# A change to a kernel

A Trainium2 kernel in raw Bass. Each change is traced through the code before it is run; then its result is given, and at the end why.

## The inputs

From the reference program:

~~~python
D_MODEL = 2048
BATCH = 1
SEQ = 128
DEPTH = 2
DEC_BATCH = 1
DEC_SEQ = 128
PAST_LEN = 128
GRID_W = 64
HEAD_DIM = 128
N_Q_HEADS = D_MODEL // HEAD_DIM
N_KV_HEADS = 4
Q_PER_KV = N_Q_HEADS // N_KV_HEADS
ATTN_WIDTH = N_Q_HEADS * HEAD_DIM
KV_WIDTH = N_KV_HEADS * HEAD_DIM
WINDOW = 128
BLOCK = 128
ROPE_BASE = 10000.0
SSD_WIDTH = 2 * D_MODEL
SSD_HEADDIM = 64
N_SSD_HEADS = SSD_WIDTH // SSD_HEADDIM
D_STATE = 128
N_SSD_GROUPS = 8
HEADS_PER_GROUP = N_SSD_HEADS // N_SSD_GROUPS
SSD_CHUNK = 128
D_CONV = 5
BC_WIDTH = N_SSD_GROUPS * D_STATE
CONV_WIDTH = SSD_WIDTH + 2 * BC_WIDTH
EPS = 1e-6
IN_SPLITS = (ATTN_WIDTH, KV_WIDTH, KV_WIDTH, ATTN_WIDTH, CONV_WIDTH, SSD_WIDTH, N_SSD_HEADS, N_SSD_HEADS, D_MODEL, D_MODEL)
IN_WIDTH = 19584
kernel_name = 'bidir_ssd_swa_hybrid_dit_step'
~~~

The reference program's inputs, by name, type and shape:

~~~text
x_prompt: float32 [1, 128, 2048]
x_sample: float32 [1, 128, 2048]
c: float32 [1, 2048]
cache_k: float32 [1, 2, 128, 4, 128]
cache_v: float32 [1, 2, 128, 4, 128]
state_ssm_fwd: float32 [1, 2, 64, 64, 128]
state_ssm_bwd: float32 [1, 2, 64, 64, 128]
c_ctx: float32 [2048]
norm_g: float32 [2, 2048]
w_mod: float32 [2, 2048, 6144]
b_mod: float32 [2, 6144]
w_in: float32 [2, 2048, 19584]
conv_w: float32 [2, 5, 6144]
conv_b: float32 [2, 6144]
attn_sink: float32 [2, 16]
a_log_fwd: float32 [2, 64]
a_log_bwd: float32 [2, 64]
dt_bias_fwd: float32 [2, 64]
dt_bias_bwd: float32 [2, 64]
d_skip: float32 [2, 64]
ssd_norm_g: float32 [2, 4096]
w_pa: float32 [2, 2048, 2048]
w_ps: float32 [2, 4096, 2048]
w_out: float32 [2, 2048, 2048]
final_norm_g: float32 [2048]
~~~

## The kernel

This version passes the check below. Parts that the changes do not touch are left out, as marked.

~~~python
from contextlib import ExitStack
import concourse.bass as bass
from concourse import mybir
F32 = mybir.dt.float32
F32R = mybir.dt.float32r
ACT = mybir.ActivationFunctionType
ALU = mybir.AluOpType
AX_X = mybir.AxisListType.X
P = 128
D_MODEL = 2048
DEPTH = 2
TOK = 128
# ... lines 13 to 20 left out
HG = NH // NG
# ... lines 22 to 25 left out
SCALE = HEAD_DIM ** -0.5
N = 512
KT = D_MODEL // P
# ... lines 29 to 55 left out
SLOTS = 5
RING = 4
MOD_N = 1024
# ... lines 59 to 64 left out
    L, lc = divmod(c, CHUNKS)
# ... lines 66 to 71 left out
    after = {}
# ... lines 73 to 83 left out
def on_dve(m):
    q, kt = divmod(m, KT)
    return q == 11 or (kt % 3 != 2 and kt < 15 if q < 7 else kt % 2 == 0)
# ... lines 87 to 95 left out
    for at, n in counts:
# ... lines 97 to 140 left out
class Chain:
    def __init__(self, eng, sem):
        self.eng, self.sem, self.n = eng, sem, 0
    def link(self, ins):
        ins.then_inc(self.sem, 1)
        self.n += 1
        return self.n
    def wait(self, n=None):
# ... lines 149 to 154 left out
def layout(inputs):
# ... lines 156 to 166 left out
    shift, scale, gate = [w_mod[:, :, i * D_MODEL:(i + 1) * D_MODEL].reshape(DEPTH, D_MODEL, -1, n) for i, n in enumerate((N, N, MOD_N))]
    columns = np.concatenate([np.concatenate([shift, scale], axis=3), gate], axis=2)
    given["w_mod"] = columns.reshape(DEPTH, KT, P, 6, MOD_N).transpose(0, 3, 1, 2, 4)
    both = np.stack([given["state_ssm_fwd"][0], given["state_ssm_bwd"][0]], axis=1)
# ... lines 171 to 173 left out
def build(nc, a, o):
    with ExitStack() as ctx:
# ... lines 176 to 181 left out
        hT_h = sb("hT_h", [P, KT, 256], F32R)
        hT_l = sb("hT_l", [P, KT, 256], F32R)
# ... lines 184 to 200 left out
        def part(n, at=None):
# ... lines 202 to 219 left out
        h32 = [part(1024, 1024 * i) for i in range(4)]
# ... lines 221 to 223 left out
        xT = part(4096, 5376)
# ... lines 225 to 254 left out
        mcol = sb("mcol", [P, 2, 2, KT])
        SA = sb("SA", [P, NQ, NH])
# ... lines 257 to 262 left out
        PM = ctx.enter_context(nc.psum_tensor("PM", [P, 4, 512], F32))
# ... lines 264 to 275 left out
        S = {}
        def s_(name):
            if name not in S:
                S[name] = sem(name)
            return S[name]
# ... lines 281 to 301 left out
        def hi_half(act, c, i, n=N):
# ... lines 303 to 306 left out
            act.activation(w_h[:, k % RING, :, 0:n], half_raw(k, n), ACT.Copy).then_inc(hi_ready, 1)
        def lo_half(dve, c, i, n=N):
            k = K(c, i)
            dve.wait_ge(hi_ready, k + 1)
            dve.tensor_tensor(w_l[:, k % RING, :, 0:n], half_raw(k, n),
                              w_h[:, k % RING, :, 0:n].bitcast(F32), ALU.subtract).then_inc(lo_ready, 1)
        def mm_half(pe, c, i, kind, banks, hi, lo, last=7):
# ... lines 314 to 321 left out
            for kk in range(2):
                kt, wh = 2 * i + kk, w_h[:, k % RING, kk, :]
                if kind == "tok":
                    for s in range(2):
                        tk = slice(s * TOK, (s + 1) * TOK)
                        pe.matmul(tok_out(s), hi[:, kt, tk], wh, start=kt == 0, stop=False, skip_group_check=True)
                        pe.matmul(tok_out(s), lo[:, kt, tk], wh, start=False, stop=False, skip_group_check=True)
                else:
                    for t in range(tiles):
                        cs = slice(t * P, (t + 1) * P)
                        pe.matmul(ch_out(t), wh[:, cs], hi[:, kt], start=kt == 0 and t % 2 == 0, stop=False, skip_group_check=True)
                        pe.matmul(ch_out(t), wh[:, cs], lo[:, kt], start=False, stop=False, skip_group_check=True)
            pe.wait_ge(lo_ready, k + 1)
            for kk in range(2):
                kt, wl = 2 * i + kk, w_l[:, k % RING, kk, :]
                if kind == "tok":
                    for s in range(2):
                        mm = pe.matmul(tok_out(s), hi[:, kt, s * TOK:(s + 1) * TOK], wl, start=False, stop=kt == last_kt,
                                       skip_group_check=True)
                else:
                    for t in range(tiles):
                        mm = pe.matmul(ch_out(t), wl[:, t * P:(t + 1) * P], hi[:, kt], start=False, stop=kt == last_kt,
                                       skip_group_check=True)
            mm.then_inc(w_used, 1)
        def mod_tile(pe, m):
            q, kt = divmod(m, KT)
            first = kt == min(k % KT for k in PE_TILES if k // KT == q)
# ... lines 349 to 360 left out
            for j in range(4):
                mm = pe.matmul(A[32 * j:32 * j + 32, 3, 0:256], cond[:, kt, :], held[:, j * 256:(j + 1) * 256],
                               start=first, stop=kt == KT - 1, skip_group_check=True)
# ... lines 364 to 371 left out
        def tile_add(dve, m):
            q, kt = divmod(m, KT)
# ... lines 374 to 380 left out
            for s in range(2):
                acc, c = mod_sums(q, s), cond[:, kt, s:s + 1]
                if first:
                    ins = dve.tensor_scalar(acc, raw[:, n % SLOTS, :], c, None, ALU.mult)
                else:
                    ins = dve.scalar_tensor_tensor(out=acc, in0=raw[:, n % SLOTS, :], scalar=c, in1=acc, op0=ALU.mult, op1=ALU.add)
            ins.then_inc(mod_added, 1)
# ... lines 388 to 396 left out
        def mod_evac(act, q):
            if q < 4 or q == 10:
                act.wait_ge(mod_used, max(i for i, m in enumerate(PE_TILES) if m // KT == q) + 1)
            else:
                act.wait_ge(s_("mod_summed"), q - 3 - (q == 11))
            act.wait_ge(s_("modsb_read"), q)
            act.activation(modsb[:], A[:, 3, 0:256], ACT.Copy).then_inc(s_("mod_evac"), 1)
        def cols_out(q):
            return A[:, 0, 0:16] if q == 0 else A[:, 3, 256:272] if q < 4 else A[:, 2, 0:16]
        def mod_cols(pe, q):
            pe.wait_ge(s_("mod_evac"), q + 1)
            pe.wait_ge(s_("modsb_read"), q)
            for c in range(2):
                mm = pe.matmul(cols_out(q)[:, c * 8:(c + 1) * 8], modsb[:, c * P:(c + 1) * P], cst[:, K_MOD:K_MOD + 8],
                               start=c == 0, stop=True, skip_group_check=True)
            mm.then_inc(s_("mod_cols"), 1)
        def mod_scale(dve, ch, q, cols_done):
            layer, g = MOD_CHUNKS[q]
            dve.wait_ge(s_("mod_cols"), cols_done)
            ks = slice(4 * g, 4 * g + 4)
            for w in range(2):
                ins = dve.tensor_tensor(mcol[:, :, w, ks].rearrange("p s (j c) -> p c j s", c=2),
                                        cols_out(q).rearrange("p (c w j s) -> p w c j s", c=2, w=2, s=2)[:, w],
                                        modcol[:, layer, w, ks].rearrange("p (j c) -> p c j", c=2)
                                        .unsqueeze(3).to_broadcast([P, 2, 2, 2]), ALU.add)
            ins.then_inc(s_("modsb_read"), 1)
            dve.wait_ge(s_("modsb_read"), q + 1)
            ch.link(dve.scalar_tensor_tensor(out=mcol[:, :, 1, ks], in0=mcol[:, :, 1, ks], scalar=1.0,
# ... lines 425 to 430 stand in the diff
            dve.tensor_tensor(modg[:, half], modsb[:], gbias[:, half], ALU.add).then_inc(s_("modsb_read"), 1)
        def bank_wait(pe, par, use):
            pe.wait_ge(bank_free[par], use + 1)
        def chunk_done(eng, c, n=8):
            eng.wait_ge(w_used, K(c, n - 1) + 1)
        def wait_alone(eng, semaphore, value):
            eng.wait_ge(semaphore, value)
            eng.sem_inc(wait_passed, 1)
        def end_phase(eng):
            eng.drain().then_inc(phase_done[me[0]], 1)
        def after_phase(eng, L, idx):
            for e, semaphore in phase_done.items():
                if e != me[0]:
                    wait_alone(eng, semaphore, L * PHASES + idx + 1)
        def span(start, n):
            return slice(start, start + n) if isinstance(start, int) else bass.ds(start, n)
        def taps(j, tile):
            return chw[:, j * 48 + tile:j * 48 + tile + 1]
        def pair(par):
            return PM[:, 2 * par:2 * par + 2, :]
        def bc_banks(k):
            return (pair(1), pair(0), A[:, 1:3, :], pair(1))[k]
        def psum_sub(banks, t):
# ... lines 454 to 459 stand in the diff
            def load(src):
                n = at[0]
                at[0] += 1
                slot_free(sp, n)
                sp.dma_start(raw[:, n % SLOTS, 0:src.shape[-1]], src).then_inc(raw_loaded[n % SLOTS], DMA)
            def mod_words(m):
                L, col = MOD_CHUNKS[m // KT]
                return a["w_mod"][L, col, m % KT]
            def tile_to_z(m):
                if KT <= m < GROUP_TILES:
                    sp.wait_ge(mod_used, m - Z_SLOTS + 1)
                if FILLERS <= m < FILLERS + 8:
                    chunk_done(sp, PH_PA + 7)
                if m >= FILLERS + 8:
                    sp.wait_ge(mod_used, PE_TILES.index(m - 8) + 1)
                sp.dma_start(Zt[:, z_slot(m), :], mod_words(m)).then_inc(z_loaded[z_slot(m)], DMA)
            def half(L, c, i, w, block):
                load(w[L, block, i])
                k = K(c, i)
                if k in RAW_TILES:
                    load(mod_words(RAW_TILES[k]))
                for m in Z_LOAD.get(k, ()):
                    tile_to_z(m)
            def chunk(L, c, w, block, halves=8):
# ... lines 484 to 513 left out
            for t in range(2):
                cs = slice(768 * t, 768 * (t + 1))
# ... lines 516 to 523 left out
        def _(pe):
# ... lines 525 to 538 left out
                return pe.matmul(out, lhsT, rhs, start=start, stop=stop, skip_group_check=True)
            pe.wait_ge(s_("const_loaded"), DMA)
            pe.wait_ge(s_("c_loaded"), 2 * DMA)
            transpose(A[:, 0, 0:32], rows[0:32, 2]).then_inc(s_("c_T"), 1)
            pe.wait_ge(s_("mod_rows_loaded"), 4 * DMA)
            transpose(A[:, 1, 0:96], rows[0:96, 3]).then_inc(s_("mod_rows_T"), 1)
            end_phase(pe)
            pe.wait_ge(s_("cond_ready"), 1)
            def layer(L, more):
                base, ub = L * CHUNKS, L * USES
                def rows_T():
                    pe.wait_ge(s_("rows_loaded"), (L + 1) * 4 * DMA)
                    if L == 0:
                        pe.wait_ge(s_("modsb_read"), 4)
                    else:
                        pe.wait_ge(s_("mod_evac"), 11)
                    transpose(A[:, 3, 0:120], rows[0:120, 0])
                    transpose(A[:, 3, 120:240], rows[0:120, 1])
                    transpose(A[:, 3, 240:320], rows[0:80, 2]).then_inc(s_("rows_T"), 1)
                def x_T(q):
                    pe.wait_ge(s_("xn_ready"), L * 4 + q + 1)
                    if L == 0 and q == 2:
                        pe.wait_ge(s_("modcol_ready"), 1)
                    if L == 0 and q == 3:
                        pe.wait_ge(s_("xT_copied"), 2)
# ... lines 564 to 570 stand in the diff
                            mm = transpose(x_banks(q)[:, t // 2, (t % 2) * 256 + s * P:(t % 2) * 256 + (s + 1) * P],
                                           src[:, s, (4 * q + t) * P:(4 * q + t + 1) * P])
                    mm.then_inc(s_("xn_T"), 1)
                def dt_T():
                    pe.wait_ge(s_("dt_copied"), L + 1)
                    for s in range(2):
                        mm = transpose(A[:, 0, 256 + s * P:256 + (s + 1) * P], dtT[:, s * P:(s + 1) * P])
                    mm.then_inc(s_("dt_T"), 1)
                if L == 0:
                    for m in range(KT):
                        mod_tile(pe, m)
                        if m in (12, 13, 14):
                            x_T(m - 12)
                    mod_cols(pe, 0)
                    x_T(3)
                    for m in range(KT, KT + AHEAD):
                        mod_tile(pe, m)
                else:
                    gate = FILLERS
                    for m in range(8):
                        mod_tile(pe, gate + m)
                    for q in range(3):
                        x_T(q)
                        if q == 0:
                            for m in range(8, 10):
                                mod_tile(pe, gate + m)
# ... lines 597 to 609 stand in the diff
                        bank_wait(pe, 0, ub + U_BC)
                    mm_half(pe, c, i, "ch" if lc else "dt", bc_banks(lc - 1) if lc else A[:, 0:1, :], hT_h, hT_l)
                    if L == 0:
                        for m in Z_RUN.get(at, ()):
                            mod_tile(pe, m)
                        if at in (4, 12, 20):
                            mod_cols(pe, (4, 12, 20).index(at) + 1)
                    else:
                        if at == 1:
                            x_T(3)
                        if at < 3:
                            for m in range(10 + 2 * at, 12 + 2 * at):
                                mod_tile(pe, gate + m)
                    if at == 23:
                        rows_T()
                    if at == 27:
                        dt_T()
                end_phase(pe)
                end_phase(pe)
                def log_decays():
                    pe.wait_ge(s_("dA_ready"), L + 1)
                    pe.wait_ge(s_("chw_ready"), L + 1)
                    pe.wait_ge(s_("const_cast"), 1)
                    fp32(A[:, 3, 0:256].rearrange("p (d s n) -> p d s n", d=2, s=2)[:, 0], Umat, SA[:, 8:10, :], True)
                    fp32(A[:, 3, 0:256].rearrange("p (d s n) -> p d s n", d=2, s=2)[:, 1], Lmat, SA[:, 10:12, :], False)
# ... lines 635 to 640 left out
                halves(base + PH_BC + 3, "ch", 1, ub + U_BC + 1, hT_h, hT_l, {3: [log_decays]})
# ... lines 642 to 721 left out
                def ssd_body(g, steps):
                    halves(base + PH_SSD + g * 2, "ch", 0, ub + U_SSD + g, hT_h, hT_l, steps)
                    halves(base + PH_SSD + g * 2 + 1, "tok", 1, ub + U_SSD + g, hT_h, hT_l, steps, first=8)
# ... lines 725 to 730 left out
                def ps_body(j, steps):
                    halves(base + PH_PS + j * 3, "tok", 0, ub + U_PS + j, hT_h, hT_l, steps)
# ... lines 733 to 741 left out
                def k_T():
# ... lines 743 to 746 left out
                    for b, src in enumerate((kraw, qt[:, 1], qt[:, 0])):
                        for h in range(N_KV):
                            mm = transpose(A[:, b, h * P:(h + 1) * P], src[:, h * P:(h + 1) * P])
                    mm.then_inc(s_("k_T"), 1)
                halves(base + PH_KV, "tok", 0, ub + U_KV, hT_h, hT_l, {5: [lambda: mod_cols(pe, 6)]} if L == 0 else {})
                halves(base + PH_KV + 1, "tok", 1, ub + U_KV, hT_h, hT_l, {7: [k_T]})
# ... lines 753 to 787 left out
                def q_body(g, steps):
                    st = dict(steps)
                    st[13] = [lambda: q_scores(g)]
                    halves(base + PH_Q + g * 2, "tok", 0, ub + U_Q + g, hT_h, hT_l, st)
                    halves(base + PH_Q + g * 2 + 1, "ch", 1, ub + U_Q + g, hT_h, hT_l, st, first=8)
# ... lines 793 to 807 left out
                def pa_body(j, steps):
                    c = base + PH_PA + j * 2
                    halves(c, "tok", 0, ub + U_PA + j, hT_h, hT_l, steps)
# ... lines 811 to 842 left out
        def _(act):
            me[0] = "act"
            ch = Chain(act, act_chain)
            F = ACT
# ... lines 847 to 855 left out
            act.activation(cond[:, :, 0:2].rearrange("p k s -> p s k"), A[:, 0, 0:32].rearrange("p (s k) -> p s k", s=2), F.Silu)\
                .then_inc(s_("cond_ready"), 1)
            act.wait_ge(s_("mod_rows_T"), 1)
            act.activation(modcol[:].rearrange("p l w k -> p (l w k)"), A[:, 1, 0:96], F.Copy).then_inc(s_("modcol_ready"), 1)
            end_phase(act)
            def squares_x(j, x_chunks):
                act.wait_ge(s_("x_loaded"), 2 * DMA)
                if x_chunks:
                    act.wait_ge(s_("xnew"), x_chunks)
                for s in range(2):
                    if ch.n:
                        ch.wait()
                    ch.link(act.activation(sq_dump, x2[:, s, j * N:(j + 1) * N], F.Square, accum_out=ssx[:, s, j:j + 1]))
                if x_chunks > 4 and j < 3:
                    ch.wait()
                    act.sem_inc(s_("squared"), 1)
                if j == 3:
                    ch.wait()
                    act.sem_inc(s_("ss_ready"), 1)
                    ch.reset()
            def layer(L, more):
                base = L * CHUNKS
                def params():
                    act.wait_ge(s_("rows_T"), L + 1)
                    act.activation(chw[:], A[:, 3, 0:320], F.Copy).then_inc(s_("chw_ready"), 1)
# ... lines 881 to 889 stand in the diff
                        .then_inc(s_("xT_copied"), 1)
                def dt_copy():
                    chunk_done(act, base + PH_DT)
                    act.activation(dtT, A[:, 0, 0:256], F.Copy).then_inc(s_("dt_copied"), 1)
                def dt_exp():
                    act.wait_ge(s_("dt_abs"), L + 1)
                    act.activation(dte, dtd, F.Exp, scale=-1.0).then_inc(s_("dt_exp"), 1)
                def dt_ln():
                    act.wait_ge(s_("dt_u"), L + 1)
                    act.activation(dtv, dtu, F.Ln).then_inc(s_("dt_ln"), 1)
                def center(k):
                    chunk_done(act, base + PH_BC + k)
                    act.wait_ge(s_("chw_ready"), L + 1)
                    act.wait_ge(s_("conv_silu"), L * 12 + k)
                    if L and k == 0:
                        act.wait_ge(s_("x_stored"), L * 8 * DMA)
                    for t in range(4):
                        mm = act.activation(xc[:, t * 256:(t + 1) * 256].rearrange("p (s n) -> p s n", s=2),
                                            psum_sub(bc_banks(k), t), F.Identity,
                                            bias=taps(5, 32 + 4 * k + t), scale=taps(2, 32 + 4 * k + t))
                    mm.then_inc(s_("conv_center"), 1)
                def bc_silu(k):
                    act.wait_ge(s_("conv_done"), L * 12 + k + 1 + ONE)
                    act.activation(BC[:, 4 * k:4 * k + 4, :].rearrange("p t n -> p (t n)"), xc, F.Silu)\
                        .then_inc(s_("conv_silu"), 1)
                def H_hi():
                    act.wait_ge(s_("acsT_done"), L + 1)
                    act.activation(H[:].rearrange("p d s n -> p (d s n)"), A[:, 0, :], F.Copy).then_inc(s_("H_hi"), 1)
# ... lines 918 to 924 left out
                if L == 0:
# ... lines 926 to 933 left out
                    act.activation(sel[:], sel32, F.Copy).then_inc(s_("const_cast"), 1)
# ... lines 935 to 951 left out
                def cb_odd(q):
                    act.wait_ge(s_("cb_done"), L * NG + q + 1)
                    act.activation(BC[:, q, :], A[:, q % 4, 0:256], F.Copy)
                    act.activation(Bt(q), A[:, q % 4, 256:384], F.Copy).then_inc(s_("cb_odd"), 1)
# ... lines 956 to 960 left out
                def xt_evac(q):
# ... lines 962 to 964 left out
                    act.activation(xt[:], PM[:, 2:4, :], F.Copy).then_inc(s_("xt_ready"), 1)
                def exp(q, h):
# ... lines 967 to 971 left out
                    for d in range(2):
                        for s in range(2):
                            ins = act.activation(e[:, d, s, :], A[:, 2 + h % 2, (2 * d + s) * P:(2 * d + s + 1) * P],
                                                 F.Relu, scale=-1.0, bias=SA[:, 2 * d + s, q * HG + h:q * HG + h + 1])
                    ch.link(ins)
                    ch.wait()
                    act.activation(e, e, F.Exp, scale=-1.0).then_inc(s_("exp_done"), 1)
                def y_hi(q):
                    act.wait_ge(s_("yT_done"), L * NG + q + 1)
                    src = A[:, 0:2, :] if q == NG - 1 else PM[:, 2:4, :]
                    for t in range(4):
                        mm = act.activation(yT_h[:, q * 4 + t, :], src[:, t // 2, (t % 2) * 256:(t % 2 + 1) * 256], F.Copy,
                                            scale=chw[:, 288 + q * 4 + t:289 + q * 4 + t])
                    mm.then_inc(s_("y_hi"), 1)
                def stores(q):
                    act.wait_ge(s_("stf_done"), L * NG + q + 1)
                    act.activation(xw[:], A[:, 2:4, :], F.Copy).then_inc(s_("st_stored"), 1)
                def squares(q):
# ... lines 990 to 995 left out
                    act.activation(sm[:, 0, 0:2], ss[:], F.Copy).then_inc(s_("yss_ready"), 1)
# ... lines 997 to 1003 left out
                def conv(g):
# ... lines 1005 to 1009 left out
                    for t in range(4):
                        mm = act.activation(xc[:, t * 256:(t + 1) * 256].rearrange("p (s n) -> p s n", s=2),
                                            psum_sub(pair(0), t), F.Identity,
                                            bias=taps(5, 4 * g + t), scale=taps(2, 4 * g + t))
                    mm.then_inc(s_("conv_center"), 1)
                def silu(g):
                    act.wait_ge(s_("conv_done"), L * 12 + 4 + g + 1)
                    ins = act.activation(xc, xc, F.Silu)
                    ins.then_inc(s_("xc_ready"), 1)
                    act.wait_ge(s_("xc_ready"), L * NG + g + 1)
                    act.sem_inc(s_("conv_silu"), 1)
# ... lines 1021 to 1034 left out
                def sigmoid(c, use):
# ... lines 1036 to 1040 left out
                    act.sem_inc(bank_free[0], 1)
# ... lines 1042 to 1062 left out
                def k_evac():
                    after_phase(act, L, 5)
                    chunk_done(act, base + PH_KV)
                    act.activation(qt[:, 0], PM[:, 0], F.Copy).then_inc(s_("kc_ready"), 1)
                def kT_evac():
                    act.wait_ge(s_("k_T"), L + 1)
                    act.activation(kT[:].rearrange("p g b n -> p b g n"),
                                   A[:, 0:3, :].rearrange("p b (g n) -> p b g n", g=4), F.Copy).then_inc(s_("kT_ready"), 1)
                    chunk_done(act, base + PH_KV + 1)
                    act.wait_ge(s_("kv_loaded"), (L + 1) * 2 * DMA)
                    act.activation(vA[:, 2], PM[:, 2], F.Copy)
                    act.activation(vA[:, 1], PM[:, 3], F.Copy).then_inc(bank_free[1], 1)
# ... lines 1075 to 1079 left out
                def q_evac(g):
                    chunk_done(act, base + PH_Q + g * 2)
                    act.wait_ge(s_("q_T"), L * 4 + g + ONE)
                    act.activation(qt[:, 0], PM[:, 0], F.Copy).then_inc(s_("qc_ready"), 1)
                def qT_evac(g):
                    act.wait_ge(s_("q_T"), L * 4 + g + 1 + ONE)
                    act.wait_ge(s_("scores_done"), L * 4 + g + ONE)
                    act.activation(qT[:].rearrange("p s h n -> p s (h n)"), A[:, 0:2, :], F.Copy).then_inc(s_("qT_ready"), 1)
                def soft(g):
                    act.wait_ge(s_("nm_ready"), L * 4 + g + 1)
                    act.wait_ge(s_("p_T"), L * 4 + g + ONE)
                    for h in range(4):
                        act.activation(Pc[:, h], A[:, 2, h * P:(h + 1) * P], F.Exp, bias=sm[:, 1, h:h + 1], scale=SCALE,
                                       accum_out=sm[:, 2, h:h + 1])
                    for h in range(4):
                        act.activation(Pl[:, h], A[:, h // 2, (h % 2) * 256:(h % 2 + 1) * 256], F.Exp,
                                       bias=sm[:, 1, 4 + h:5 + h], scale=SCALE, accum_out=sm[:, 2, 4 + h:5 + h])
                    act.activation(sm[:, 4], sm[:, 3], F.Exp).then_inc(s_("exps_done"), 1)
                def attn_steps(q):
                    G = L * 4 + q
                    def pT_evac():
                        act.wait_ge(s_("p_T"), G + 1 + ONE)
                        act.activation(PT[:], A[:, 0:3, :], F.Copy).then_inc(s_("PT_ready"), 1)
# ... lines 1103 to 1105 left out
                    def a_hi():
                        act.wait_ge(s_("a_read"), G + 1 + ONE)
                        act.activation(aT_h[:, span(q * 4, 4), :],
                                       zaT.rearrange("p (k n) -> p k n", k=4), F.Copy).then_inc(s_("a_hi"), 1)
# ... lines 1110 to 1119 left out
                def m_hi(q):
                    act.wait_ge(s_("m_T"), L * 4 + q + 1 + ONE)
                    act.activation(mT_h[:, span(q * 4, 4), :],
                                   m_banks(q).rearrange("p b (k n) -> p (b k) n", k=2), F.Copy).then_inc(s_("m_hi"), 1)
# ... lines 1124 to 1157 left out
            for t in range(2):
                act.activation(x2[:, 1, 768 * t:768 * (t + 1)], x2[:, 1, 768 * t:768 * (t + 1)], F.Copy, scale=rstd[:, 1:2])\
                    .then_inc(s_("y_act"), 1)
        @block.vector
        def _(dve):
# ... lines 1163 to 1172 left out
            def tt(out, a_, b_, op):
                return dve.tensor_tensor(out, a_, b_, op)
            dve.sem_inc(bank_free[0], 1)
            dve.sem_inc(bank_free[1], 1)
# ... lines 1177 to 1183 left out
            def rope(src, out):
                x = src.rearrange("p (h c f w) -> p h c f w", h=4, c=2, f=2)
# ... lines 1186 to 1189 left out
                tt(ov, src.rearrange("p (h n) -> p h n", h=4),
                   cst[:, K_COS:K_COS + P].unsqueeze(1).to_broadcast([P, 4, P]), ALU.mult)
                for f in range(2):
                    for c in range(2):
                        k = tt(r[:, :, c, f], x[:, :, c, 1 - f],
                               sin[:, c, f].unsqueeze(1).to_broadcast([P, 4, 32]), ALU.mult)
                ch.link(k)
                ch.wait()
                return tt(out, out, rtmp, ALU.add)
            tap_done = {}
            def conv_taps(banks, tile, freed, which=(0, 1, 3, 4)):
# ... lines 1201 to 1204 left out
                for j in which:
                    d = j - 2
                    lo_, hi_ = max(0, -d), TOK - max(0, d)
                    for t, (acc, u) in enumerate(at):
# ... lines 1209 to 1211 left out
                        ins = dve.scalar_tensor_tensor(out=o_, in0=u[:, :, lo_ + d:hi_ + d], scalar=taps(j, tile + t),
                                                       in1=o_, op0=ALU.mult, op1=ALU.add)
                        if not (j == 4 and t == 3):
                            tap_done[t] = ch.link(ins)
                if which[-1] == 4:
                    ins.then_inc(freed, 1)
            def x_rstd(count):
                dve.wait_ge(s_("ss_ready"), count)
                ch.link(dve.tensor_reduce(rstd[:], ssx[:], AX_X, ALU.add))
                ch.wait()
                dve.tensor_scalar(rstd[:], rstd[:], 1.0 / D_MODEL, EPS, ALU.mult, ALU.add).then_inc(s_("mean_ready"), 1)
                dve.wait_ge(s_("rstd_ready"), count)
            def resid(L, j, par):
                if j == 0 and par == 0:
                    after_phase(dve, L, 8)
                chunk_done(dve, L * CHUNKS + PH_OUT + j * 2 + par)
                dve.wait_ge(s_(f"gb_loaded{par}"), (L * 2 + j + 1) * 4 * DMA)
                tt(gb[par][:], pair(par), gb[par][:], ALU.mult).then_inc(bank_free[par], 1)
                dve.wait_ge(bank_free[par], L * USES + U_OUT + j + 2)
                tt(x2[:, :, span(j * (2 * N) + par * N, N)], gb[par][:], xch[par][:], ALU.add).then_inc(s_("xnew"), 1)
            def layer(L, more):
                base, ub = L * CHUNKS, L * USES
                def norm_x(q):
                    cs = slice(q * N, (q + 1) * N)
                    for s in range(2):
                        ins = dve.tensor_scalar((xn if L else x2)[:, s, cs], x2[:, s, cs], rstd[:, s:s + 1], None, ALU.mult)
                    ins.then_inc(s_("xn_ready"), 1)
# ... lines 1239 to 1262 stand in the diff
                    ch.link(tt(z4, A[:, 0, 256:512].rearrange("p (s n) -> p s n", s=2),
                               dtb.unsqueeze(1).to_broadcast([P, 2, 2 * NH]), ALU.add))
                    ch.wait()
                    dve.scalar_tensor_tensor(out=dtd, in0=dtz, scalar=-1.0, in1=dtz, op0=ALU.mult, op1=ALU.max).then_inc(s_("dt_abs"), 1)
                def dt_u():
                    dve.wait_ge(s_("dt_exp"), L + 1)
                    dve.tensor_scalar(dtu, dte, 1.0, None, ALU.add).then_inc(s_("dt_u"), 1)
                def dt_end():
                    dve.wait_ge(s_("dt_u"), L + 1)
                    ch.link(dve.tensor_scalar(dtd, dtu, -1.0, None, ALU.add))
                    ch.wait()
                    ch.link(tt(dte, dte, dtd, ALU.subtract))
                    dve.wait_ge(s_("dt_ln"), L + 1)
                    ch.link(dve.reciprocal(dtu, dtu))
                    ch.wait()
                    ch.link(tt(dte, dte, dtu, ALU.mult))
                    ch.link(dve.scalar_tensor_tensor(out=dtz, in0=dtz, scalar=0.0, in1=dtv, op0=ALU.max, op1=ALU.add))
                    ch.wait()
                    dt_v = SA[:, 4:8, :].rearrange("p (d s) n -> p s d n", d=2)
                    ch.link(tt(dt_v, dte.rearrange("p (s d n) -> p s d n", s=2, d=2),
                               dtz.rearrange("p (s d n) -> p s d n", s=2, d=2), ALU.add))
                    ch.wait()
                    for d in range(2):
                        ins = tt(SA[:, 8 + 2 * d:10 + 2 * d, :], SA[:, 4 + 2 * d:6 + 2 * d, :],
                                 arow[:, d * NH:(d + 1) * NH].unsqueeze(1).to_broadcast([P, 2, NH]), ALU.mult)
                    ins.then_inc(s_("dA_ready"), 1)
                    end_phase(dve)
                    end_phase(dve)
                def conv_bc(k, half):
                    par, use = ((1, 0), (0, 0), (0, 1), (1, 1))[k]
                    if half == 0:
                        dve.wait_ge(s_("conv_center"), L * 12 + k + 1)
                    conv_taps(bc_banks(k), 32 + 4 * k, bank_free[par], ((0, 1), (3, 4))[half])
                    if half:
                        dve.wait_ge(bank_free[par], ub + U_BC + use + 2)
                        dve.sem_inc(s_("conv_done"), 1)
                def cumulative():
                    dve.wait_ge(s_("acs_ready"), L + 1)
                    ch.link(dve.tensor_copy(SA[:, 0:4, :].rearrange("p q n -> p (q n)"), A[:, 3, 0:256]))
                    ch.wait()
                    tt(SA[:, 12:14, :], A[:, 3, 256:384].rearrange("p (d n) -> p d n", d=2), SA[:, 0:4:2, :], ALU.subtract)\
                        .then_inc(s_("tail_ready"), 1)
                def H_lo():
                    dve.wait_ge(s_("H_hi"), L + 1)
                    Hl = H[64:128].rearrange("p d s n -> p (d s n)")
                    tt(Hl, A[64:128, 0, :], Hl.bitcast(F32), ALU.subtract).then_inc(s_("H_ready"), 1)
                def decay_dt():
                    dve.wait_ge(s_("ew_exp"), L + 1)
                    ch.link(tt(SA[:, 12:14, :], SA[:, 12:14, :], SA[:, 4:8:2, :], ALU.mult))
                st = {27: [params], 31: [dt_abs, lambda: conv_bc(0, 0)], 32: [dt_u, lambda: conv_bc(0, 1)], 33: [dt_end],
                      34: [lambda: conv_bc(1, 0)], 35: [lambda: conv_bc(1, 1)], 37: [lambda: conv_bc(2, 0)],
                      38: [lambda: conv_bc(2, 1)], 39: [H_lo, cumulative]}
                if L == 0:
                    x_rstd(1)
                    for q in range(4):
# ... lines 1318 to 1325 stand in the diff
                else:
                    def residual_done():
                        resid(L - 1, 1, 1)
                        end_phase(dve)
                    def first_h():
# ... lines 1331 to 1339 stand in the diff
                        h(3)
                    st[2] = [residual_done]
                    st[3] = [first_h]
                    for q in range(1, 4):
                        st[3 + q] = [lambda q=q: h_lo(q)]
                for at in range(8 * FIRST):
                    g, (lc, ii) = at // 8, divmod(at % 8, 2)
                    lo_half(dve, base + lc, 2 * g + ii, N if lc else 2 * NH)
                    for step in st.get(at, ()):
                        step()
                    if at == 8:
                        ch.reset()
                halves(base + PH_BC + 3, st, first=32)
                ch.reset()
                def cb_even(q):
                    dve.wait_ge(s_("cb_done"), L * NG + q + 1)
                    dve.tensor_copy(BC[:, q, :], A[:, q % 4, 0:256])
                    dve.tensor_copy(Bt(q), A[:, q % 4, 256:384]).then_inc(s_("cb_even"), 1)
                def masked(q):
                    if q == 0:
                        dve.wait_ge(s_("cb_even"), L * 4 + 4)
                        dve.wait_ge(s_("cb_odd"), L * 4 + 4)
                    for d, mask in enumerate((Umat, Lmat)):
                        ins = tt(CBm(q)[:, d], CB(q), mask.unsqueeze(1).to_broadcast([P, 2, P]), ALU.mult)
                    ch.link(ins)
                def M(q, h):
# ... lines 1366 to 1370 left out
                    ch.link(tt(ev, ev, SA[:, 4:8, q * HG + h].unsqueeze(2).to_broadcast([P, 4, P]), ALU.mult))
                    ch.wait()
                    ch.link(tt(e, e, CBm(q), ALU.mult))
                    ch.wait()
                    tt(e[:, 0], e[:, 0], e[:, 1], ALU.add).then_inc(s_("M_ready"), 1)
                def y_off(q):
                    dve.wait_ge(s_("yoff_done"), L * NG + q + 1)
                    hv = "p (h n) -> p h n"
                    for d, to in enumerate((yo, yo_b)):
                        ins = tt(to.rearrange(hv, h=HG), A[:, d, :].rearrange(hv, h=HG),
                                 SA[:, 14 + d, q * HG:(q + 1) * HG].unsqueeze(2).to_broadcast([P, HG, HP]), ALU.mult)
                    ins.then_inc(s_("yoff_read"), 1)
                    dve.wait_ge(s_("yoff_read"), L * NG + q + 1)
                    ch.link(tt(yo, yo, yo_b, ALU.add))
                def add_y(q):
# ... lines 1386 to 1388 left out
                    tt(y[:], y[:], A[:, 0:2, :], ALU.add).then_inc(s_("y_read"), 1)
                    dve.wait_ge(s_("y_read"), G + 1)
                    ch.link(tt(y[:, 1], y[:, 1], yo, ALU.add))
                    ch.wait()
                    dve.wait_ge(bank_free[1], ub + U_SSD + q + 2)
                    tt(y[:], y[:], zs[:], ALU.mult).then_inc(s_("yz_ready"), 1)
                def scale_y(q):
                    dve.wait_ge(s_("yrstd_ready"), L * NG + q + 1)
                    for s in range(2):
                        ins = dve.tensor_scalar(y[:, s], y[:, s], rstd[:, s:s + 1], None, ALU.mult)
                    ins.then_inc(s_("yn_ready"), 1)
                def y_lo(q):
                    dve.wait_ge(s_("y_hi"), L * NG + q + 1)
                    src = A[:, 0:2, :] if q == NG - 1 else PM[:, 2:4, :]
                    for t in range(4):
                        ins = dve.scalar_tensor_tensor(out=yT_l[:, q * 4 + t, :], in0=src[:, t // 2, (t % 2) * 256:(t % 2 + 1) * 256],
                                                       scalar=chw[:, 288 + q * 4 + t:289 + q * 4 + t],
                                                       in1=yT_h[:, q * 4 + t, :].bitcast(F32), op0=ALU.mult, op1=ALU.subtract)
                    ins.then_inc(s_("yT_read"), 1)
# ... lines 1408 to 1419 left out
                def conv_2(g):
                    conv_taps(pair(0), 4 * g, bank_free[0], (3, 4))
                    dve.wait_ge(bank_free[0], ub + U_SSD + g + 2)
                    dve.sem_inc(s_("conv_done"), 1)
# ... lines 1424 to 1435 left out
                def gate_s(q):
# ... lines 1437 to 1440 left out
                    ins = tt(x2[:, :, cs], PM[:, 2:4, :], sg[:], ALU.mult)
                    ins.then_inc(s_("sg_used"), 1)
                    dve.wait_ge(s_("sg_used"), L * 8 + q + 1 + ONE)
                    dve.sem_inc(bank_free[1], 1)
# ... lines 1445 to 1466 left out
                def k_rope():
# ... lines 1468 to 1472 left out
                    dve.sem_inc(bank_free[0], 1)
# ... lines 1474 to 1479 left out
                def q_rope(g):
# ... lines 1481 to 1487 left out
                    dve.sem_inc(bank_free[0], 1)
                def maxima(g):
# ... lines 1490 to 1497 left out
                    ch.link(dve.scalar_tensor_tensor(out=v(1), in0=v(0), scalar=SCALE, in1=sk, op0=ALU.mult, op1=ALU.max))
                    ch.wait()
                    ch.link(dve.tensor_scalar(sm[:, 1], sm[:, 1], -1.0, None, ALU.mult))
                    ch.wait()
                    tt(v(3), v(1), sk, ALU.add).then_inc(s_("nm_ready"), 1)
                def normalize(g):
                    G = L * 4 + g
                    dve.wait_ge(s_("exps_done"), G + 1)
                    ch.link(tt(sm[:, 5], sm[:, 2], sm[:, 4], ALU.add))
# ... lines 1507 to 1509 left out
                    tt(Pc[:], Pc[:], sm[:, 5, 0:4].unsqueeze(2).to_broadcast([P, 4, P]), ALU.mult)
                    tt(Pl[:], Pl[:], sm[:, 5, 4:8].unsqueeze(2).to_broadcast([P, 4, 256]), ALU.mult).then_inc(s_("p_ready"), 1)
                def attn_steps(q):
                    G = L * 4 + q
                    def a_mul():
# ... lines 1515 to 1517 left out
                        for s in range(2):
                            ins = tt(zv[:, :, s], A[:, 3 - s, :].rearrange("p (h n) -> p h n", h=4), zv[:, :, s], ALU.mult)
                        ins.then_inc(s_("a_read"), 1)
                        dve.wait_ge(s_("a_hi"), G + 1)
                        sl = span(q * 4, 4)
                        tt(aT_l[:, sl, :], zaT.rearrange("p (k n) -> p k n", k=4), aT_h[:, sl, :].bitcast(F32), ALU.subtract)\
# ... lines 1524 to 1535 left out
                def gain(j):
                    dve.wait_ge(s_("fng_loaded"), DMA)
                    dve.wait_ge(s_("squared"), j + 1)
                    cs = slice(j * N, (j + 1) * N)
                    tt(x2[:, :, cs], x2[:, :, cs], fng[:, cs].unsqueeze(1).to_broadcast([P, 2, N]), ALU.mult).then_inc(s_("xg_ready"), 1)
                def merge(q):
# ... lines 1542 to 1545 left out
                    tt(m32[:], PM[:, 2:4, :], sg[:], ALU.mult).then_inc(s_("sg_used"), 1)
                    dve.wait_ge(s_("sg_used"), L * 8 + q + 4 + 1 + ONE)
                    dve.sem_inc(bank_free[1], 1)
                    cs = span(q * N, N)
                    tt(m32[:], m32[:], x2[:, :, cs], ALU.add).then_inc(s_("m_ready"), 1)
                def m_lo(q):
                    dve.wait_ge(s_("m_hi"), L * 4 + q + 1)
                    sl = span(q * 4, 4)
                    tt(mT_l[:, sl, :], m_banks(q).rearrange("p b (k n) -> p (b k) n", k=2), mT_h[:, sl, :].bitcast(F32),
                       ALU.subtract).then_inc(s_("mT_ready"), 1)
# ... lines 1556 to 1587 left out
            for t in range(2):
                cs = slice(768 * t, 768 * (t + 1))
                dve.tensor_scalar(x2[:, 0, cs], x2[:, 0, cs], rstd[:, 0:1], None, ALU.mult).then_inc(s_("y_dve"), 1)
            cs = slice(3 * N, 4 * N)
            for s in range(2):
                ins = dve.scalar_tensor_tensor(out=x2[:, s, cs], in0=x2[:, s, cs], scalar=rstd[:, s:s + 1], in1=fng[:, cs],
                                               op0=ALU.mult, op1=ALU.mult)
            ins.then_inc(s_("y_dve"), 1)
        @block.gpsimd
        def _(pool):
# ... lines 1598 to 1609 left out
            def rms(count, width, ready, done):
                wait_alone(pool, s_(ready), count)
                ch.link(pool.tensor_scalar(rstd[:], sm[:, 0, 0:2], 1.0 / width, EPS, ALU.mult, ALU.add))
# ... lines 1613 to 1618 left out
            def layer(L, more):
# ... lines 1620 to 1642 left out
                def ssd_group(q):
# ... lines 1644 to 1648 left out
                    for d in range(2):
                        ins = pool.tensor_tensor(xw[:, d].rearrange(hv, h=HG), xt[:, 0].rearrange(hv, h=HG),
                                                 SA[:, 12 + d, q * HG:(q + 1) * HG].unsqueeze(2).to_broadcast([P, HG, HP]), ALU.mult)
                    ins.then_inc(s_("xw_ready"), 1)
                    if q:
                        wait_alone(pool, s_("yT_done"), G)
                    for s in range(2):
                        ins = pool.tensor_tensor(y[:, s].rearrange(hv, h=HG), xt[:, s].rearrange(hv, h=HG),
                                                 SA[:, 16, q * HG:(q + 1) * HG].unsqueeze(2).to_broadcast([P, HG, HP]), ALU.mult)
                    ins.then_inc(s_("yD_ready"), 1)
# ... lines 1659 to 1704 left out
                def gate_and_x(j):
                    par, cs = j % 2, slice(j * N, (j + 1) * N)
# ... lines 1707 to 1755 left out
~~~

## The check

Each version is built for the chip and then run in the instruction-level simulator with its race detector on. The run must end, and the outputs must be finite and agree with the reference within bounds. A version can fail by a data race, a semaphore race, a deadlock, NaN or inf, wrong values, a read of memory that it has not written, or a refusal by the build. The simulator fills memory that was never written with NaN and refuses most reads of bytes that still belong to an earlier tile.

## Change 1, to the kernel above

~~~diff
--- before.py
+++ after.py
@@ -425,6 +425,7 @@
                                              in1=modcol[:, layer, 2, ks].unsqueeze(1).to_broadcast([P, 2, 4]),
                                              op0=ALU.add, op1=ALU.mult))
             ch.wait()
+            dve.sem_inc(s_("mcol_ready"), 1)
         def mod_gate(dve, q, half, layer):
             dve.wait_ge(s_("mod_evac"), q + 1)
             dve.wait_ge(s_("gbias_loaded"), (layer + 1) * 8 * DMA)
@@ -454,6 +455,9 @@
             return banks[:, t // 2, (t % 2) * 256:(t % 2 + 1) * 256].rearrange("p (s n) -> p s n", s=2)
         def x_banks(q):
             return (pair(1), pair(0), A[:, 1:3, :], pair(0))[q]
+        def h_source(L, q, t, s):
+            at = t * 256 + s * P
+            return x_banks(q)[:, t // 2, at % 512:at % 512 + P] if L else xT[:, q * 1024 + at:q * 1024 + at + P]
         @block.sync
         def _(sp):
             at = [0]
@@ -564,7 +568,8 @@
                     if L and q == 2:
                         pe.wait_ge(s_("modsb_read"), 10)
                     if L and q == 3:
-                        pe.wait_ge(s_("h32_ready"), L * 4 + 2)
+                        pe.wait_ge(s_("h32_ready"), L * 8 + 4)
+                        pe.wait_ge(s_("hT_hi"), L * 8 + 4)
                     src = xn if L else x2
                     for t in range(4):
                         for s in range(2):
@@ -597,13 +602,14 @@
                 for at in range(8 * FIRST):
                     g, (lc, ii) = at // 8, divmod(at % 8, 2)
                     c, i = base + lc, 2 * g + ii
-                    if at % 8 == 0:
-                        pe.wait_ge(s_("hT_ready"), L * 4 + g + 1)
+                    if at % 8 < 2:
+                        pe.wait_ge(s_("hT_ready"), L * 8 + 2 * g + at % 8 + 1)
                     if at in (2, 4, 6):
                         if L == 0:
                             pe.wait_ge(s_("xT_copied"), 4)
                         elif at > 2:
-                            pe.wait_ge(s_("h32_ready"), L * 4 + 4)
+                            pe.wait_ge(s_("h32_ready"), L * 8 + 8)
+                            pe.wait_ge(s_("hT_hi"), L * 8 + 8)
                     if at == 2:
                         bank_wait(pe, 1, ub + U_BC)
                     if at == 4:
@@ -881,9 +887,25 @@
                     act.wait_ge(s_("small_loaded"), (L + 1) * 5 * DMA)
                     act.activation(arow, arow, F.Exp).then_inc(s_("arow_exp"), 1)
                 def h_hi(q):
-                    act.wait_ge(s_("h32_ready"), L * 4 + q + 1)
-                    act.activation(hT_h[:, 4 * q:4 * q + 4].rearrange("p k n -> p (k n)"), h32[q], F.Copy)\
-                        .then_inc(s_("hT_hi"), 1)
+                    if L and q:
+                        act.wait_ge(s_("h32_ready"), L * 8 + 2 * q + 2)
+                        act.activation(hT_h[:, 4 * q:4 * q + 4].rearrange("p k n -> p (k n)"), h32[q], F.Copy)\
+                            .then_inc(s_("hT_hi"), 2)
+                        return
+                    act.wait_ge(s_("mcol_ready"), L * 4 + q + 1)
+                    if L:
+                        act.wait_ge(s_("xn_T"), L * 4 + q + 1)
+                    else:
+                        act.wait_ge(s_("xT_copied"), q + 1)
+                    for pr in range(2):
+                        if L and pr:
+                            act.wait_ge(s_("h32_ready"), L * 8 + 1)
+                        for t in (2 * pr, 2 * pr + 1):
+                            for s in range(2):
+                                kt = 4 * q + t
+                                ins = act.activation(hT_h[:, kt, s * P:(s + 1) * P], h_source(L, q, t, s), F.Identity,
+                                                     bias=mcol[:, s, 0, kt:kt + 1], scale=mcol[:, s, 1, kt:kt + 1])
+                        ins.then_inc(s_("hT_hi"), 1)
                 def xT_copy(q):
                     act.wait_ge(s_("xn_T"), q + 1)
                     act.activation(xT[:, q * 1024:(q + 1) * 1024], x_banks(q).rearrange("p b n -> p (b n)"), F.Copy)\
@@ -1239,24 +1261,27 @@
                 def params():
                     dve.wait_ge(s_("arow_exp"), L + 1)
                     dve.tensor_scalar(arow, arow, -1.0, None, ALU.mult).then_inc(s_("arow_ready"), 1)
-                def h(q):
+                def h(q, pairs=(0, 1)):
                     if L == 0:
                         dve.wait_ge(s_("xT_copied"), q + 1)
                     else:
                         dve.wait_ge(s_("xn_T"), L * 4 + q + 1)
-                    for t in range(4):
-                        for s in range(2):
-                            at = t * 256 + s * P
-                            kt = 4 * q + t
-                            src = x_banks(q)[:, t // 2, at % 512:at % 512 + P] if L else xT[:, q * 1024 + at:q * 1024 + at + P]
-                            ins = dve.tensor_scalar(h32[q][:, at:at + P], src, mcol[:, s, 1, kt:kt + 1], mcol[:, s, 0, kt:kt + 1],
-                                                    ALU.mult, ALU.add)
-                    ins.then_inc(s_("h32_ready"), 1)
-                def h_lo(q):
-                    dve.wait_ge(s_("hT_hi"), L * 4 + q + 1)
-                    hs = hT_h[:, 4 * q:4 * q + 4].rearrange("p k n -> p (k n)")
-                    tt(hT_l[:, 4 * q:4 * q + 4].rearrange("p k n -> p (k n)"), h32[q], hs.bitcast(F32), ALU.subtract)\
-                        .then_inc(s_("hT_ready"), 1)
+                    for pr in pairs:
+                        if L and q == 0 and pr == 0:
+                            dve.wait_ge(s_("hT_hi"), L * 8 + 1)
+                        for t in (2 * pr, 2 * pr + 1):
+                            for s in range(2):
+                                at, kt = t * 256 + s * P, 4 * q + t
+                                ins = dve.tensor_scalar(h32[q][:, at:at + P], h_source(L, q, t, s), mcol[:, s, 1, kt:kt + 1],
+                                                        mcol[:, s, 0, kt:kt + 1], ALU.mult, ALU.add)
+                        ins.then_inc(s_("h32_ready"), 1)
+                def h_lo(q, pairs=(0, 1)):
+                    for pr in pairs:
+                        dve.wait_ge(s_("hT_hi"), L * 8 + 2 * q + pr + 1)
+                        dve.wait_ge(s_("h32_ready"), L * 8 + 2 * q + (2 if L else pr + 1))
+                        ks = slice(4 * q + 2 * pr, 4 * q + 2 * pr + 2)
+                        tt(hT_l[:, ks].rearrange("p k n -> p (k n)"), h32[q][:, 512 * pr:512 * pr + 512],
+                           hT_h[:, ks].rearrange("p k n -> p (k n)").bitcast(F32), ALU.subtract).then_inc(s_("hT_ready"), 1)
                 def dt_abs():
                     dve.wait_ge(s_("dt_T"), L + 1)
                     z4 = dtz.rearrange("p (s n) -> p s n", s=2)
@@ -1318,8 +1343,9 @@
                         norm_x(q)
                     dve.wait_ge(s_("modcol_ready"), 1)
                     mod_scale(dve, ch, 0, 1)
-                    h(0)
-                    h_lo(0)
+                    for pr in range(2):
+                        h(0, (pr,))
+                        h_lo(0, (pr,))
                     for g in range(3):
                         st[8 * g + 6] = [lambda g=g: mod_scale(dve, ch, g + 1, g + 2), lambda g=g: h(g + 1)]
                         st[8 * g + 7] = [lambda g=g: h_lo(g + 1)]
@@ -1331,9 +1357,9 @@
                         x_rstd(L + 1)
                         norm_x(0)
                         norm_x(1)
-                        h(0)
+                        h(0, (1, 0))
+                        h_lo(0)
                         norm_x(2)
-                        h_lo(0)
                         norm_x(3)
                         h(1)
                         h(2)
~~~

### Trace

1. The hunks, in order.
   - `mod_scale` gains `dve.sem_inc(s_("mcol_ready"), 1)` after `ch.wait()`.
   - `h_source` is new: a 128-column slice of `x_banks(q)` if L, else of `xT`.
   - `x_T(3)` at L=1 waits h32_ready L*8+4 and hT_hi L*8+4.
   - The PE loop waits hT_ready at at%8 = 0 and 1, and h32_ready/hT_hi L*8+8 at at = 4 and 6.
   - `h_hi` computes hT_h from the source through `Identity` with mcol scale and bias, except for L=1 with q>=1.
   - `h` and `h_lo` work by pairs of tiles, and h32_ready, hT_hi and hT_ready now count 8 per layer.
   - The L=0 start alternates h and h_lo by pair. In `first_h`, `h(0, (1, 0))` and `h_lo(0)` come before `norm_x(2)`.

2. mcol_ready. Is mcol complete when the sequencer increment fires? The w=1 add carries modsb_read, and DVE waits q+1 on it. The w=0 add precedes it in DVE's strict FIFO. The multiply is linked and `ch.wait()` precedes the `sem_inc`, so the increment follows completion. Layer 0 reaches 1..4. ACT waits `L * 4 + q + 1`: 1..4 at L=0, and 5 at L=1 for q=0. The calls for layer 1 are in omitted lines. Layer 1's `h(0)` needs those values from the same `mod_scale`, so the fifth call has to come before it.

3. Can DVE overwrite mcol while ACT, a new reader, is using it? `mod_scale(g+1)` stands after `h_lo(g)`, which waits hT_hi 2g+2. That count is reached when ACT's reads for g have finished. The slices 4g..4g+3 are also disjoint. Layer 1's rewrite comes later still on DVE.

4. L=0, q=0. ACT waits mcol_ready 1 and xT_copied 1, writes kt 0,1 (hT_hi 1), then kt 2,3 (hT_hi 2). DVE: `h(0,(0,))` gives h32_ready 1; `h_lo` waits hT_hi 1 and h32_ready 1, giving hT_ready 1. Pair 1 gives 2, 2, 2. A middle trip, q=2: ACT makes 5 and 6; `h_lo` waits 5 and 6. The last, q=3, ends at 8. The old `h_hi(q)` waited on h32_ready, which itself followed xT_copied q+1 and `mod_scale`, so the new waits ask for nothing later than the old one did.

5. L=1, q=0, banks. x_banks(0) is PM banks 2 and 3; `t // 2` selects the bank. ACT pr=0 reads bank 2 after xn_T 5. DVE takes pr=1 first, bank 3, and h32_ready becomes 9. DVE's pr=0 then waits hT_hi `L * 8 + 1` = 9, so ACT has left bank 2. ACT pr=1 waits h32_ready 9, so DVE has left bank 3. The Trainium skill on PSUM counts a read against a read on one bank and quadrant as a collision; the two crossed waits keep the engines on opposite banks. Neither first half depends on the other engine, so there is no cycle here.

6. `h_lo(0)` at L=1: pr=0 waits hT_hi 9 and h32_ready 10; pr=1 waits 10 and 10. Both DVE products are complete although pair 1 was made first. The `2 if L` term covers that reversed order.

7. L=1, q>=1. DVE produces 11,12 / 13,14 / 15,16. ACT waits 8+2q+2 = 12, 14, 16 and increments hT_hi by 2, to 12, 14, 16. `h_lo(1)` waits 11, then 12; both are met by the jump to 12. Is an increment of 2 allowed? The Trainium skill's overview lists compute semaphores by 1, yet no printed builder check refuses another value. It remains a small doubt for the build.

8. PE consumption. at=0 reads kt 0,1 and waits hT_ready L*8+1; at=1 reads kt 2,3 and waits L*8+2. For g=2, at=16 and 17 wait L*8+5 and L*8+6, matching kt 8,9 and 10,11. at=24 and 25 wait +7 and +8. Later trips of each group read pairs already waited for.

9. PE rewriting the x banks at L=1. at=2 writes pair(1), after hT_ready 10, which implies ACT and DVE have both read it. x_T(3) writes pair(0) after h32_ready 12, when h(1) has read it. at=4 writes pair(0) and at=6 writes A 1:3; both follow h32_ready 16. ACT reads no x bank for q>=1. At L=0 the banks are released by xT_copied as before.

10. Does the extra hT_hi wait deadlock? x_T(3), at at==1, now needs `h_hi(1)`, hT_hi 12. That needs h32_ready 12 from h(1), which precedes h(2) and h(3) in `first_h`, so DVE blocked at h(3) has already supplied it. PE has finished at=0 and 1 by then, so with RING=4 ACT may pass hi_half for 4 and 5. `h_hi(1)` must therefore sit no later than that on ACT; its slot is in omitted lines. The at=4 wait on hT_hi 16 needs `h_hi(3)` before hi_half 8. DVE's steps `st[3 + q]` put h_lo at 4, 5, 6; nothing printed puts ACT later. No printed line makes a cycle.

11. `norm_x(2)` now follows `h_lo(0)`, so x_T(2) depends on ACT's `h_hi(0)`. That needs xn_T 5, from x_T(0), which needs only `norm_x(0)`; PE issues x_T(0) before x_T(2). ACT must already issue `h_hi(0)` before hi_half 4, since that waits for PE's at=0, which needs hT_ready. This closes on the printed order.

12. Overwrites. At L=1 ACT writes hT_h after xn_T 5; PE's layer 0 matmuls precede that transpose and complete in program order. xT at L=0 has ACT as its last reader, and `h_lo(3)` waits hT_hi 8 before DVE goes on, so later reuse by DVE follows the read. PE's at=24 and 25 likewise come after hT_ready.

13. Operands and values. The activation reads fp32 SBUF or PSUM with [P,1] scale and bias, a form `center` already has, and writes the F32R hT_h like the old copy. ACT rounds its affine once where DVE may round twice, but hT_l is h32 minus the actual hT_h, so hi plus lo still restores h32. Slices of 512 columns match two kt of 256.

14. Weighing: the riskiest access is the shared PSUM read of x_banks(0), closed by the hT_hi L*8+1 and h32_ready L*8+1 waits. What remains is the unseen ACT slot for `h_hi(1)` and the increment of 2. No fault follows from the printed lines, so the version is expected to pass, with deadlock as the leading alternative.

Verdict before the run: it passes the check (chance of passing: 80 in 100).

### Result

The version passed the check.

## Why change 1 passed

A near version failed with a data race:

~~~text
PsumBankConflict: PSUM bank conflict (core 0): Activation READ(PM) and the earlier DVE READ(PM) both use PSUM bank 2, partitions 0-31, and nothing orders them: the earlier instruction is DVE instruction #1265 and engine Activation is only synchronized with DVE instructions through #1259.
[cut]
~~~

From that version to this one:

~~~diff
--- before.py
+++ after.py
@@ -888,16 +888,23 @@
                     act.activation(arow, arow, F.Exp).then_inc(s_("arow_exp"), 1)
                 def h_hi(q):
+                    if L and q:
+                        act.wait_ge(s_("h32_ready"), L * 8 + 2 * q + 2)
+                        act.activation(hT_h[:, 4 * q:4 * q + 4].rearrange("p k n -> p (k n)"), h32[q], F.Copy)\
+                            .then_inc(s_("hT_hi"), 2)
+                        return
                     act.wait_ge(s_("mcol_ready"), L * 4 + q + 1)
-                    if L == 0:
+                    if L:
+                        act.wait_ge(s_("xn_T"), L * 4 + q + 1)
+                    else:
                         act.wait_ge(s_("xT_copied"), q + 1)
-                    else:
-                        act.wait_ge(s_("xn_T"), L * 4 + q + 1)
-                    for t in range(4):
-                        for s in range(2):
-                            kt = 4 * q + t
-                            ins = act.activation(hT_h[:, kt, s * P:(s + 1) * P], h_source(L, q, t, s), F.Identity,
-                                                 bias=mcol[:, s, 0, kt:kt + 1], scale=mcol[:, s, 1, kt:kt + 1])
-                        if t % 2:
-                            ins.then_inc(s_("hT_hi"), 1)
+                    for pr in range(2):
+                        if L and pr:
+                            act.wait_ge(s_("h32_ready"), L * 8 + 1)
+                        for t in (2 * pr, 2 * pr + 1):
+                            for s in range(2):
+                                kt = 4 * q + t
+                                ins = act.activation(hT_h[:, kt, s * P:(s + 1) * P], h_source(L, q, t, s), F.Identity,
+                                                     bias=mcol[:, s, 0, kt:kt + 1], scale=mcol[:, s, 1, kt:kt + 1])
+                        ins.then_inc(s_("hT_hi"), 1)
                 def xT_copy(q):
                     act.wait_ge(s_("xn_T"), q + 1)
@@ -1261,4 +1268,6 @@
                         dve.wait_ge(s_("xn_T"), L * 4 + q + 1)
                     for pr in pairs:
+                        if L and q == 0 and pr == 0:
+                            dve.wait_ge(s_("hT_hi"), L * 8 + 1)
                         for t in (2 * pr, 2 * pr + 1):
                             for s in range(2):
@@ -1270,5 +1279,5 @@
                     for pr in pairs:
                         dve.wait_ge(s_("hT_hi"), L * 8 + 2 * q + pr + 1)
-                        dve.wait_ge(s_("h32_ready"), L * 8 + 2 * q + pr + 1)
+                        dve.wait_ge(s_("h32_ready"), L * 8 + 2 * q + (2 if L else pr + 1))
                         ks = slice(4 * q + 2 * pr, 4 * q + 2 * pr + 2)
                         tt(hT_l[:, ks].rearrange("p k n -> p (k n)"), h32[q][:, 512 * pr:512 * pr + 512],
@@ -1349,7 +1358,6 @@
                         norm_x(0)
                         norm_x(1)
-                        for pr in range(2):
-                            h(0, (pr,))
-                            h_lo(0, (pr,))
+                        h(0, (1, 0))
+                        h_lo(0)
                         norm_x(2)
                         norm_x(3)
~~~

The riskiest place is layer 1, q = 0, where ACT and DVE now both read `x_banks(0)`, PM banks 2 and 3. The skill's PSUM page decides it: two engines on one bank and quadrant collide, reads against reads included, so the two reads need an order.

ACT takes bank 2 first and DVE, through `h(0, (1, 0))`, bank 3. Then `dve.wait_ge(s_("hT_hi"), L * 8 + 1)` (9) keeps DVE off bank 2 until ACT's first pair is done. `act.wait_ge(s_("h32_ready"), L * 8 + 1)` (9) keeps ACT off bank 3 until DVE's first pair is done. Neither first pair waits for the other engine's reads of these banks (`mcol_ready`, on which ACT does wait, is raised by DVE before its `h(0)`), so the waits form no cycle. For q = 1 to 3 ACT copies `h32[q]` and reads no x bank. Because pair 1 comes first, `h_lo` waits for h32_ready 10 before either half.

The near version began both engines on pair 0 after xn_T 5, with no wait between their reads of the same bank. Its message names ACT and DVE reads of PM, bank 2, unordered. The message prints no source lines, but among the x banks only q = 0 uses bank 2, and changing only the printed lines removed the fault, so the pair is `h_hi(0)` and `h(0, (0,))`. In the near version ACT also read the other x banks for q = 1 to 3 beside DVE, which the early `return` removes.

The trace in hindsight. Step 5 decided it: it names the read against read collision and both crossed waits at 9. Its sentence that neither first half depends on the other engine is too wide: ACT's first half waits for `mcol_ready` 5, which DVE raises. DVE raises it before its own first half, so the conclusion of no cycle stands. Step 6 recounts correctly (9 and 10, then 10 and 10), as does step 7 (12, 14, 16).

Step 12 overstates: "xT has ACT as its last reader". DVE's `h(3)` reads xT too, and the code orders neither reader last; its closing by `h_lo(3)` waiting hT_hi 8 still stands.

Step 10, the fifth `mcol_ready` call in step 2, and step 11's "closes on the printed order" rest partly on left-out lines: the ACT slots of `h_hi` and layer 1's `mod_scale`. The pass settles those for the checker, and the increment of 2 for build and simulator. A chip run of that increment is not run.

To carry over. When a second engine starts reading a PSUM tile that another engine already reads, list the banks each reads in order and require a semaphore wait between their visits to each shared bank and quadrant. With crossed waits, check that each engine's first visit waits for nothing that the other does only after its own first wait in the pair, and recount waits on a counter whose producer order was reversed.
